# A change to a kernel

A Trainium2 kernel in Tile for eight cores. Each change is traced through the code before it is run; then its result is given, and at the end why.

## The inputs

From the reference program:

~~~python
D_MODEL = 2048
BATCH = 1
SEQ = 512
DEPTH = 1
HEAD_DIM = D_MODEL // 16
N_HEADS_MOBA = 6
N_HEADS_FOX = 6
N_HEADS_MEM = 4
W_MOBA = N_HEADS_MOBA * HEAD_DIM
W_FOX = N_HEADS_FOX * HEAD_DIM
W_MEM = N_HEADS_MEM * HEAD_DIM
MIX_WIDTH = W_MOBA + W_FOX + W_MEM
IN_WIDTH = 4 * W_MOBA + 4 * W_FOX + N_HEADS_FOX + 2 * W_MEM
N_MEM = 256
MOBA_BLOCK = 256
MOBA_TOPK = 3
MOBA_Q_CHUNK = 16
FOX_Q_BLOCK = 128
T5_BUCKETS = 32
T5_MAX_DIST = 128
EPS = 1e-6
NEG = -1e30
kernel_name = "hybrid_moba_fox_memory_parallel_heads"
_drawn_inputs = setup_float32
def setup_float32(seed: int = 0) -> dict:
    key = jax.random.key(0)
    ks = jax.random.split(key, 11)
    f32 = jnp.float32
    x = jax.random.normal(ks[0], (BATCH, SEQ, D_MODEL), f32)
    mem = jax.random.normal(ks[1], (BATCH, N_MEM, D_MODEL), f32)
    w_in = jax.random.normal(ks[2], (DEPTH, D_MODEL, IN_WIDTH), f32) * D_MODEL ** -0.5
    b_forget = 2.0 + 0.5 * jax.random.normal(ks[3], (DEPTH, N_HEADS_FOX), f32)
    w_mem_kv = jax.random.normal(ks[4], (DEPTH, D_MODEL, 2 * W_MEM), f32) * D_MODEL ** -0.5
    w_out = jax.random.normal(ks[5], (DEPTH, MIX_WIDTH, D_MODEL), f32) * MIX_WIDTH ** -0.5
    g_pre = 1.0 + 0.1 * jax.random.normal(ks[6], (DEPTH, D_MODEL), f32)
    g_post = 1.0 + 0.1 * jax.random.normal(ks[7], (DEPTH, D_MODEL), f32)
    g_mem = 1.0 + 0.1 * jax.random.normal(ks[8], (DEPTH, D_MODEL), f32)
    rel_bias = 0.5 * jax.random.normal(ks[9], (N_HEADS_MOBA, T5_BUCKETS), f32)
    return {"x": x, "mem": mem, "w_in": w_in, "b_forget": b_forget, "w_mem_kv": w_mem_kv,
            "w_out": w_out, "g_pre": g_pre, "g_post": g_post, "g_mem": g_mem,
            "rel_bias": rel_bias}
def setup_float32(seed=0):
    import zlib
    import numpy as np
    out = dict(_drawn_inputs(seed))
    spreads = {}
    factors = {'g_mem': 2.897}
    for name, (base, spread) in spreads.items():
        noise = np.random.default_rng([zlib.crc32(name.encode()), seed]).standard_normal(out[name].shape)
        drawn = base * np.exp(spread * noise) if base else spread * noise
        out[name] = jnp.asarray(drawn.astype(out[name].dtype))
    for name, factor in factors.items():
        out[name] = (out[name] * factor).astype(out[name].dtype)
    return out
def setup_inputs():
    return {k: jnp.asarray(v).astype(jnp.bfloat16) for k, v in setup_float32(0).items()}
~~~

## The kernel

This version passes the check below.

~~~python
import math
import numpy as np
import concourse.bass as bass
from concourse import mybir
from concourse.libnrt import PhysicalAddress, get_dma_mask_from_physical, logical_to_physical_core_id
BF16 = mybir.dt.bfloat16
F32 = mybir.dt.float32
ACT = mybir.ActivationFunctionType
ALU = mybir.AluOpType
S, D, DH = 512, 2048, 128
KT = D // 128
NT = S // 128
EPS = 1e-6
BIG = 1e30
SCALE = DH ** -0.5
NKEY = (256, 256, 384, 512)
GROUPS = [list(range(8))]
def input_shard_spec():
    return {}
def _bucket(d):
    n = max(d, 0)
    if n < 16:
        return n
    nf = np.float32(n)
    large = 16 + int(np.float32(np.log(nf / np.float32(16)) / np.float32(math.log(8.0))) * np.float32(16))
    return min(large, 31)
def _constants():
    import ml_dtypes
    bf = ml_dtypes.bfloat16
    ident = np.eye(128, dtype=np.float32)
    tri = np.tril(np.ones((128, 128)))
    maskd = np.where(tri > 0, 0.0, BIG)
    mask = np.zeros((128, 2, 256), np.float32)
    mask[:, 0, :128] = maskd
    mask[:, 0, 128:] = BIG
    mask[:, 1, 128:] = maskd
    selw = np.zeros((128, 136), np.float32)
    selw[np.arange(128), 8 * (np.arange(128) % 16) + 7] = 1.0
    grp = (np.arange(128)[:, None] // 8 == np.arange(128)[None, :] // 8).astype(np.float32) / D
    ncum = np.zeros((128, 256), np.float32)
    ncum[:, :128] = -np.triu(np.ones((128, 128)))
    ncum[:, 128:] = -1.0
    strip = np.zeros((33, 768), np.float32)
    for m in range(768):
        d = 511 - m
        if d < 0:
            strip[32, m] = BIG
        else:
            strip[_bucket(d), m] = -1.0
    fox = np.concatenate([mask.reshape(128, 512), ncum], axis=1).astype(bf)
    return ident.astype(bf), ident[::-1].astype(bf), fox, selw.astype(bf), grp, strip.astype(bf)
def kernel(tc, ins, outs):
    import contextlib
    nc = tc.nc
    out = outs[0]
    x, mem, w_in, w_kv, w_out = ins["x"], ins["mem"], ins["w_in"], ins["w_mem_kv"], ins["w_out"]
    g_pre, g_post, g_mem, rel_bias, b_forget = ins["g_pre"], ins["g_post"], ins["g_mem"], ins["rel_bias"], ins["b_forget"]
    id_np, flip_np, fox_np, sel_np, grp_np, strip_np = _constants()
    id_d = nc.inline_tensor(id_np, name="id_const")
    flip_d = nc.inline_tensor(flip_np, name="flip_const")
    fox_d = nc.inline_tensor(fox_np, name="fox_const")
    sel_d = nc.inline_tensor(sel_np, name="sel_const")
    grp_d = nc.inline_tensor(grp_np, name="grp_const")
    strip_d = nc.inline_tensor(strip_np, name="strip_const")
    strip_scratch = nc.dram_tensor("strip_scratch", [6, 768], BF16)
    with (
        tc.sbuf_pool(name="const", bufs=1) as const,
        tc.sbuf_pool(name="big", bufs=1) as big,
        tc.sbuf_pool(name="work", bufs=2) as work,
        tc.sbuf_pool(name="soft", bufs=4) as soft,
        tc.sbuf_pool(name="stat", bufs=4) as stat,
        tc.psum_pool(name="ps", bufs=1) as psum,
        tc.manual_schedule(),
    ):
        turn = {"t": 0, "S": 0, "P": 0, "o": 0}
        banks = {
            "t": ("t0", "t1"),
            "S": ("s0", "s1", "m0", "t1", "t0", "a2", "s1", "t1"),
            "P": ("t0", "a2", "t1", "m0", "t0", "a2", "t0", "a2"),
            "o": ("t1", "m0", "s0", "a1") + 3 * ("s0", "a1", "a0", "s1"),
        }
        def bank(kind, shape, dtype, name):
            if kind in turn:
                turn[kind] += 1
                kind = banks[kind][(turn[kind] - 1) % len(banks[kind])]
            return psum.tile(shape, dtype, name=name, tag=kind)
        ident_t = const.tile([128, 128], BF16, name="ident")
        ident = ident_t[:]
        relw = const.tile([33, 6], BF16, name="relw")
        strip_c = const.tile([33, 768], BF16, name="strip_c")
        strip_s = const.tile([6, 768], BF16, name="strip_s")
        grow = [const.tile([16, 128], BF16, name=f"grow{i}") for i in range(2)]
        gT = const.tile([128, 32], F32, name="gT")
        warm = const.tile([128, 512], BF16, name="warm")
        ones_b = const.tile([128, 128], BF16, name="ones_b")
        nhalf = const.tile([128, 2], F32, name="nhalf")
        flip_t = const.tile([128, 128], BF16, name="flip")
        flip = flip_t[:]
        fox_t = const.tile([128, 768], BF16, name="fox_c")
        mask = fox_t[:, 0:512].rearrange("p (a n) -> p a n", a=2)
        ncum = fox_t[:, 512:768]
        sel_t = const.tile([128, 136], BF16, name="selw")
        grp_t = const.tile([128, 128], F32, name="grp")
        grpf = grp_t[:]
        junk1 = const.tile([128, 1], F32, name="junk1")
        dum = const.tile([1, 64], BF16, name="dum")
        fz = const.tile([128, 2, NT], F32, name="fz")
        bfg = const.tile([128, 2], BF16, name="bfg")
        gpost = const.tile([128, 256], BF16, name="gpost")
        xres = const.tile([128, NT, 256], BF16, name="xres")
        xh = [[big.tile([128, 2, 1024], BF16, name=f"xh{h}{a}") for a in range(2)] for h in range(2)]
        wqa = big.tile([128, 8, 256], BF16, name="wqa")
        wqb = big.tile([128, 8, 256], BF16, name="wqb")
        wk = big.tile([128, KT, 256], BF16, name="wk")
        wv = big.tile([128, KT, 264], BF16, name="wv")
        wf = big.tile([128, KT, 6], BF16, name="wf")
        wg = big.tile([128, KT, 256], BF16, name="wg")
        wo = big.tile([128, 2, D], BF16, name="wo")
        mn = big.tile([128, 2, D], BF16, name="mn")
        mT = big.tile([128, KT, 256], BF16, name="mT")
        hT = big.tile([128, KT, S], BF16, name="hT")
        half = [hT[:, :, h * 256:(h + 1) * 256] for h in range(2)]
        qT = [big.tile([128, 2, 256], BF16, name=f"qT{h}") for h in range(2)]
        kT = big.tile([128, 2, S], BF16, name="kT")
        vt = [big.tile([128, 256], BF16, name=f"v{t}") for t in range(NT)]
        gate = big.tile([128, 2, S], F32, name="gate")
        yT = [big.tile([128, 2, 128], BF16, name=f"yT{t}") for t in range(NT)]
        nbias = [big.tile([128, 2, NKEY[t]], F32, name=f"nbias{t}") for t in range(NT)]
        recv = [big.tile([128, 8, 256], BF16, name=f"recv{t}") for t in range(2)] + [big.tile([128, D], BF16, name="recv2")]
        mine = big.tile([128, 256], BF16, name="mine")
        recv3 = [big.tile([128, D // 2], BF16, name=f"recv3{i}") for i in range(2)]
        fin = [big.tile([128, 8, 256], BF16, name=f"fin{t}") for t in range(NT)]
        bias_r = big.tile([128, 2, 640], BF16, name="bias_r")
        carry = big.tile([128, 2], F32, name="carry")
        rstd = big.tile([128, NT], F32, name="rstd")
        bc = big.tile([128, S], F32, name="bc")
        def ld(dst, src, **kw):
            nc.sync.dma_start(out=dst, in_=src, **kw)
        def load_x(h, a, engine, w=1024, i=0):
            c = a * 1024 + i * w
            engine.dma_start(out=xh[h][a][:, :, i * w:(i + 1) * w], in_=x[0, h * 256:(h + 1) * 256, c:c + w].rearrange("(t p) d -> p t d", p=128))
        def cols(src, col, n, k0=0, k1=KT):
            return src[0, k0 * 128:k1 * 128, bass.ds(col, n)].rearrange("(k p) c -> p k c", p=128)
        load_x(0, 0, nc.scalar, 512, 0)
        nc.scalar.dma_start(out=grow[0][:], in_=g_pre[0, :].rearrange("(k p) -> k p", p=128))
        nc.scalar.dma_start(out=ident, in_=id_d[:, :])
        load_x(0, 0, nc.scalar, 512, 1)
        load_x(0, 1, nc.scalar, 512, 0)
        nc.vector.memset(warm[:], 0.0)
        nc.vector.memset(relw[:], 1.0)
        nc.gpsimd.dma_start(out=grow[1][:], in_=g_mem[0, :].rearrange("(k p) -> k p", p=128))
        nc.gpsimd.dma_start(out=strip_c[:], in_=strip_d[:, :])
        nc.gpsimd.dma_start(out=relw[0:32, :], in_=rel_bias[:, :].rearrange("o b -> b o"), allow_slow_non_contiguous=True)
        nc.vector.memset(nhalf[:], -0.5)
        nc.vector.memset(ones_b[:], 1.0)
        nc.scalar.activation(out=junk1[:], in_=nhalf[:, 0:1], func=ACT.Exp)
        nc.gpsimd.memset(kT[:, :, 256:], 0.0)
        nc.gpsimd.memset(vt[2][:], 0.0)
        nc.gpsimd.memset(vt[3][:], 0.0)
        pw = bank("m0", [128, 512], F32, "pw")
        for i in range(6):
            nc.tensor.matmul(pw[:], lhsT=warm[:, 0:128], rhs=warm[:], start=True, stop=True)
        pid = nc.partition_id()
        i3 = pid % 3
        m2 = pid % 2
        is_mem = (9 - pid) >> 3
        is_fox = (pid + 3) >> 3
        def within(v, hi):
            return nc.s_assert_within(v, 0, hi, skip_runtime_bounds_check_because="sum of role offsets over the eight core indices")
        qcol = within(i3 * 256 + is_mem * 6150 + is_fox * 3072, 6406)
        gcol = within(i3 * 256 + 2304 + is_mem * 4358 + is_fox * 3072, 6918)
        vcol = within(i3 * 256 + 1536 + is_fox * 3072, 5888)
        kcol = within(i3 * 256 + 768 + is_fox * 3072, 5888)
        orow = within(i3 * 256 + is_mem * 1536 + is_fox * 768, 1792)
        nc.gpsimd.dma_start(out=bfg[:], in_=b_forget[0:1, bass.ds(i3 * 2, 2)].broadcast_to([128, 2]), allow_slow_non_contiguous=True)
        load_x(0, 1, nc.sync, 512, 1)
        ld(wqa[:], cols(w_in, qcol, 256, 0, 8))
        for a in range(2):
            ld(wqb[:, 4 * a:4 * a + 4, :], cols(w_in, qcol, 256, 8 + 4 * a, 12 + 4 * a))
        ld(wf[:], w_in[0, :, 6144:6150].rearrange("(k p) c -> p k c", p=128), allow_slow_non_contiguous=True)
        nc.gpsimd.tensor_copy(wv[:, :, 256:258], wf[:, :, bass.ds(i3 * 2, 2)])
        def gains(i):
            pg0 = bank("m0", [128, 16], BF16, "pg0")
            nc.tensor.transpose(pg0[:], grow[i][:], ident[0:16, 0:16])
            nc.vector.tensor_copy(gT[:, 16 * i:16 * i + 16], pg0[:])
        def strips():
            for c, b in enumerate(("s1", "m0")):
                pstrip = bank(b, [6, 512], F32, "pstrip")
                nc.tensor.matmul(pstrip[:, :384], lhsT=relw[:], rhs=strip_c[:, c * 384:(c + 1) * 384], start=True, stop=True)
                nc.vector.tensor_copy(strip_s[:, c * 384:(c + 1) * 384], pstrip[:, :384])
        def transpose_group(src, dstT, g0, a, kk, b="t", evac=True):
            pt = bank(b, [128, 4, 256], BF16, "pt")
            for i in range(4):
                for t in range(2):
                    nc.tensor.transpose(pt[:, i, t * 128:(t + 1) * 128], src[:, t, (kk + i) * 128:(kk + i + 1) * 128], ident)
            def finish():
                for i in range(4):
                    k = a * 8 + kk + i
                    if kk:
                        nc.scalar.activation(out=dstT[:, k, :], in_=pt[:, i, :], func=ACT.Copy, scale=gT[:, g0 + k:g0 + k + 1])
                    else:
                        nc.vector.tensor_scalar(out=dstT[:, k, :], in0=pt[:, i, :], scalar1=gT[:, g0 + k:g0 + k + 1], scalar2=None, op0=ALU.mult)
            if evac:
                finish()
            return finish
        def transpose_part(src, dstT, g0, a):
            for kk in range(0, 8, 4):
                transpose_group(src, dstT, g0, a, kk)
        def mean_square_part(part, ms, a):
            junk = work.tile([128, 1024], BF16, name="junk", tag="junk", bufs=1)
            nc.scalar.activation(out=junk[:], in_=part[:, 0, :], func=ACT.Square, scale=D ** -0.5, accum_out=ms[:, a, 0:1])
            junk = work.tile([128, 1024], BF16, name="junkv", tag="junkv", bufs=1)
            nc.vector.tensor_tensor_reduce(out=junk[:], in0=part[:, 1, :], in1=part[:, 1, :], scale=1.0 / D, scalar=0.0, op0=ALU.mult, op1=ALU.add, accum_out=ms[:, a, 1:2])
        def make_rstd(ms, out):
            nc.gpsimd.tensor_tensor(out=out, in0=ms[:, 0, :], in1=ms[:, 1, :], op=ALU.add)
            nc.gpsimd.tensor_scalar(out=out, in0=out, scalar1=EPS, scalar2=None, op0=ALU.add)
            nc.gpsimd.tensor_tensor(out=out, in0=out, in1=nhalf[:], op=ALU.pow)
        def split2(src, shape, name):
            hi = stat.tile(shape, BF16, name=f"{name}_hi", tag=f"{name}_hi", bufs=2)
            nc.vector.tensor_copy(hi[:], src)
            lo = stat.tile(shape, BF16, name=f"{name}_lo", tag=f"{name}_lo", bufs=2)
            nc.vector.tensor_tensor(out=lo[:], in0=src, in1=hi[:], op=ALU.subtract)
            return hi, lo
        def make_bc(src, n, dst):
            parts = split2(src, [128, n], f"rs{n}")
            ps = bank("m0", [128, 512], F32, "psbc")
            for t in range(n):
                for i in range(2):
                    nc.tensor.matmul(ps[:, t * 128:(t + 1) * 128], lhsT=parts[i][:, t:t + 1].to_broadcast([128, 128]), rhs=ident, start=i == 0, stop=i == 1, skip_group_check=True)
            nc.scalar.copy(dst, ps[:, :n * 128])
        def wslice(w, k, h):
            if w is None:
                w, k = (wqa, k) if k < 8 else (wqb, k - 8)
            return w[:, k, h * 128:(h + 1) * 128]
        def proj_head(w, src, h, n=256, ps=None, ks=(0, KT)):
            if ps is None:
                ps = bank("a", [128, n], F32, "pproj")
            for k in range(*ks):
                nc.tensor.matmul(ps[:], lhsT=wslice(w, k, h), rhs=src[:, k, :n], start=k == 0, stop=k == KT - 1, skip_group_check=True)
            return ps
        def proj_v(src, ps, n=256):
            for a in range(2):
                for t in range(2):
                    for k in range(8 * a, 8 * a + 8):
                        nc.tensor.matmul(ps[t][:, :n], lhsT=src[:, k, t * 128:(t + 1) * 128], rhs=wv[:, k, 0:n], start=k == 0, stop=k == KT - 1)
        def evac_v(ps, t0, rs, forget=None):
            for t in range(2):
                if forget is not None:
                    nc.vector.scalar_tensor_tensor(out=forget[:, :, t0 + t], in0=ps[t][:, 256:258], scalar=rs[:, t:t + 1], in1=bfg[:], op0=ALU.mult, op1=ALU.add)
                nc.scalar.activation(out=vt[t0 + t][:], in_=ps[t][:, :256], func=ACT.Copy, scale=rs[:, t:t + 1])
        def gate_z(ps, hf, h):
            r = slice(hf * 256, (hf + 1) * 256)
            z = work.tile([128, 256], F32, name="z", tag="z", bufs=4)
            nc.vector.tensor_tensor(out=z[:], in0=ps[:], in1=bc[:, r], op=ALU.mult)
            th = work.tile([128, 256], F32, name="th", tag="th", bufs=4)
            nc.scalar.activation(out=th[:], in_=z[:], func=ACT.Tanh, scale=0.5)
            return lambda: nc.vector.scalar_tensor_tensor(out=gate[:, h, r], in0=th[:], scalar=1.0, in1=z[:], op0=ALU.add, op1=ALU.mult)
        def scores(t):
            n, hf = NKEY[t], t // 2
            ps = []
            for h in range(2):
                s = bank("S", [128, 512], F32, "s")
                q = qT[hf][:, h, (t % 2) * 128:(t % 2 + 1) * 128]
                nc.tensor.matmul(s[:, :n], lhsT=q, rhs=kT[:, h, :n], start=True, stop=True)
                sb = soft.tile([128, 512], F32, name="sb", tag="sb", bufs=2)
                nm = stat.tile([128, 1], F32, name="nm", tag="nm")
                nc.vector.tensor_tensor_reduce(out=sb[:, :n], in0=s[:, :n], in1=nbias[t][:, h, :], scale=1.0, scalar=3.0e38, op0=ALU.add, op1=ALU.min, accum_out=nm[:])
                p = soft.tile([128, 512], BF16, name="p", tag="p", bufs=4)
                sm = stat.tile([128, 1], F32, name="sm", tag="sm")
                nc.scalar.activation(out=p[:, :n], in_=sb[:, :n], func=ACT.Exp, bias=nm[:], scale=-1.0, accum_out=sm[:])
                ps.append((p, sm))
            return ps
        def normalise(t, ps):
            n = NKEY[t]
            rss, res = [], []
            for p, sm in ps:
                rs = stat.tile([128, 1], F32, name="rs", tag="rs")
                nc.vector.reciprocal(rs[:], sm[:])
                rss.append(rs)
            for (p, sm), rs in zip(ps, rss):
                pn = soft.tile([128, 512], BF16, name="pn", tag="pn")
                nc.vector.tensor_scalar(out=pn[:, :n], in0=p[:, :n], scalar1=rs[:], scalar2=None, op0=ALU.mult)
                res.append(pn)
            return res
        def p_transpose(t, pns):
            jn = NKEY[t] // 128
            pT = work.tile([128, 2, 4, 128], BF16, name="pT", tag="pT", bufs=4)
            for h in range(2):
                pt = bank("P", [128, 4, 128], BF16, "ptp")
                for j in range(jn):
                    nc.tensor.transpose(pt[:, j, :], pns[h][:, j * 128:(j + 1) * 128], ident)
                if h:
                    nc.scalar.copy(pT[:, h, :jn, :], pt[:, :jn, :])
                else:
                    nc.vector.tensor_copy(pT[:, h, :jn, :], pt[:, :jn, :])
            return pT
        def values(t, pT, b):
            o = bank(b, [128, 2, 128], F32, "pv")
            jn = NKEY[t] // 128
            for h in range(2):
                for j in range(jn):
                    nc.tensor.matmul(o[:, h, :], lhsT=vt[j][:, h * 128:(h + 1) * 128], rhs=pT[:, h, j, :], start=j == 0, stop=j == jn - 1, skip_group_check=True)
            return lambda: nc.vector.scalar_tensor_tensor(out=yT[t][:], in0=o[:], scalar=0.5, in1=gate[:, :, t * 128:(t + 1) * 128], op0=ALU.mult, op1=ALU.mult)
        def out_part(t, osb, cs, c0=0, by="VAVA"):
            for c in cs:
                ps = bank("o", [128, 512], F32, "po")
                for h in range(2):
                    nc.tensor.matmul(ps[:], lhsT=yT[t][:, h, :], rhs=wo[:, h, c * 512:(c + 1) * 512], start=h == 0, stop=h == 1)
                dst = osb[:, (c - c0) * 512:(c - c0 + 1) * 512]
                if by[c] == "A":
                    nc.scalar.copy(dst, ps[:])
                else:
                    nc.vector.tensor_copy(dst, ps[:])
        def exchange(dst, src, sem, pattern="R (S h) n -> S (R h) n", **sizes):
            inc = cc.remote_dma_broadcast_einops(dst, src, remote_sem=sem, rearrange=pattern, sizes=sizes or None)
            cc.wait_inc(sem, inc, acquire=[dst])
        def out_proj(t, by="VAVA"):
            osb = work.tile([128, D], BF16, name="osb", tag="osb")
            out_part(t, osb, range(4), 0, by)
            if t < 2:
                exchange(recv[t][:], osb[:], cc.sems[t], "R (S h) (c n) -> S (h c) R n", c=8)
            else:
                exchange(recv[t][:], osb[:], cc.sems[t])
        def sum_bank(b):
            return bank(b, [128, 256], F32, "por")
        def sum_rows(t, po, cs=range(8)):
            for c in cs:
                src = recv[t][:, c * 256:(c + 1) * 256] if t < 3 else recv3[c // 4][:, c % 4 * 256:(c % 4 + 1) * 256]
                nc.tensor.matmul(po[:], lhsT=sel_t[:, 7 - c:135 - c], rhs=src, start=c == 0, stop=c == 7)
        def finish_rows(t, dst, po):
            junk = work.tile([128, 256], BF16, name="junk2", tag="junk2", bufs=1)
            ss = stat.tile([128, 1], F32, name="ss2", tag="ss2")
            nc.scalar.activation(out=junk[:], in_=po, func=ACT.Square, accum_out=ss[:])
            og = work.tile([128, 256], F32, name="og", tag="og")
            nc.vector.tensor_tensor(out=og[:], in0=po, in1=gpost[:], op=ALU.mult)
            r2 = stat.tile([128, 1], F32, name="r2", tag="r2")
            def scale(b="t0"):
                pg = bank(b, [128, 1], F32, "pg")
                nc.tensor.matmul(pg[:], lhsT=grpf, rhs=ss[:], start=True, stop=True)
                nc.vector.tensor_scalar(out=r2[:], in0=pg[:], scalar1=EPS, scalar2=None, op0=ALU.add)
                nc.gpsimd.tensor_tensor(out=r2[:], in0=r2[:], in1=nhalf[:, 0:1], op=ALU.pow)
            def finish():
                nc.vector.scalar_tensor_tensor(out=dst, in0=og[:], scalar=r2[:], in1=xres[:, t, :], op0=ALU.mult, op1=ALU.add)
            return scale, finish
        def out_rows(t):
            return out[0, t * 128:(t + 1) * 128, :].rearrange("(r h) (c n) -> (h c) r n", r=8, c=8)
        def share(t):
            inc = cc.remote_dma_broadcast_einops(fin[t][:], mine[:], remote_sem=cc.sems[4 + t], repeat="R p f -> S p R f")
            cc.wait_inc(cc.sems[4 + t], inc, acquire=[fin[t][:]])
        def gather_store(first, ts):
            for arm in tc.SwitchCoreId([mybir.EngineType.Pool, mybir.EngineType.SP], n=512):
                rank = arm.logical % 8
                base = arm.logical - rank
                def mask_to_zero(r):
                    here = logical_to_physical_core_id(base + r, arm.node_id_4, trn_type="TRN2")
                    there = logical_to_physical_core_id(base, arm.node_id_4, trn_type="TRN2")
                    engines = get_dma_mask_from_physical(here, there)
                    while bin(engines).count("1") > 8:
                        engines &= engines - 1
                    return engines, PhysicalAddress.from_phys(there, node_id=arm.node_id_4)
                if rank:
                    dma_mask, pa = mask_to_zero(rank)
                    for t in ts:
                        cc.remote_dma(fin[t][:, rank, :], fin[t][:, 0, :], remote_sem=cc.sems[4 + t], local_sem=cc.sems[8 + t], pid=pa.pnc, routing_id=pa.rid, dma_engine_mask=dma_mask)
                        cc.wait_inc(cc.sems[8 + t], bin(dma_mask).count("1"), acquire_for_writing=[fin[t][:, 0, :]])
                else:
                    total = sum(bin(mask_to_zero(r)[0]).count("1") for r in range(1, 8))
                    if first == 0:
                        nc.sync.dma_start(out=dum[:], in_=recv3[1][0:1, 0:64])
                    for t in range(first, ts[-1] + 1):
                        if t in ts:
                            cc.wait_inc(cc.sems[4 + t], total, acquire=[fin[t][:]])
                        nc.sync.dma_start(out=out_rows(t), in_=fin[t][:])
        def bias_moba(h):
                pb = bank(f"a{h}", [128, 512], F32, "pb")
                nc.tensor.matmul(pb[:], lhsT=flip, rhs=bias_r[:, h, 0:512], start=True, stop=True)
                pb0 = bank(("m0", "t1")[h], [128, 256], F32, "pb0")
                nc.tensor.matmul(pb0[:], lhsT=flip, rhs=bias_r[:, h, 384:640], start=True, stop=True)
                nc.scalar.copy(nbias[0][:, h, :], pb0[:])
                nc.scalar.copy(nbias[1][:, h, :], pb[:, 256:512])
                nc.scalar.copy(nbias[2][:, h, :], pb[:, 128:512])
                nc.vector.tensor_copy(nbias[3][:, h, :], pb[:])
        def bias_mem():
            for t in range(NT):
                nc.gpsimd.memset(nbias[t][:, :, 0:256], 0.0)
                if NKEY[t] > 256:
                    nc.gpsimd.memset(nbias[t][:, :, 256:], BIG)
        def fox_nlf(fz):
            az = stat.tile([128, 2, NT], F32, name="az", tag="az")
            nc.vector.tensor_scalar(out=az[:], in0=fz[:], scalar1=-1.0, scalar2=None, op0=ALU.mult)
            nc.vector.tensor_tensor(out=az[:], in0=az[:], in1=fz[:], op=ALU.max)
            nc.scalar.activation(out=az[:], in_=az[:], func=ACT.Exp, scale=-1.0)
            nc.scalar.activation(out=az[:], in_=az[:], func=ACT.Ln, bias=1.0)
            nlf = stat.tile([128, 2, NT], F32, name="nlf", tag="nlf")
            nc.vector.tensor_scalar(out=nlf[:], in0=fz[:], scalar1=0.0, scalar2=None, op0=ALU.min)
            nc.vector.tensor_tensor(out=nlf[:], in0=az[:], in1=nlf[:], op=ALU.subtract)
            nc.scalar.activation(out=junk1[:], in_=nhalf[:, 0:1], func=ACT.Exp)
            return split2(nlf[:], [128, 2, NT], "nl2")
        def fox_bias(hf, parts):
            psc = bank(("m0", "t1")[hf], [128, 2, 256], F32, "psc")
            for h in range(2):
                for i in range(2):
                    for t in range(2):
                        nc.tensor.matmul(psc[:, h, t * 128:], lhsT=parts[i][:, h, 2 * hf + t:2 * hf + t + 1].to_broadcast([128, 128]), rhs=ncum[:, :256 - 128 * t], start=i == 0 and t == 0, stop=i == 1 and t == 1, skip_group_check=True)
            if hf == 0:
                nc.scalar.copy(nbias[2][:, :, 0:256], psc[:])
                nc.scalar.copy(nbias[3][:, :, 0:256], psc[:])
                nc.vector.tensor_copy(carry[:], psc[:, :, 255])
                for a in range(2):
                    for h in range(2):
                        nc.vector.tensor_tensor(out=nbias[a][:, h, :], in0=psc[:, h, :], in1=mask[:, a, :], op=ALU.add)
            else:
                for h in range(2):
                    nc.vector.scalar_tensor_tensor(out=nbias[2][:, h, 256:384], in0=psc[:, h, 0:128], scalar=carry[:, h:h + 1], in1=mask[:, 0, 0:128], op0=ALU.add, op1=ALU.add)
                    nc.vector.scalar_tensor_tensor(out=nbias[3][:, h, 256:512], in0=psc[:, h, :], scalar=carry[:, h:h + 1], in1=mask[:, 1, :], op0=ALU.add, op1=ALU.add)
        def mean_squares():
            return stat.tile([128, 2, 2], F32, name="msx", tag="msx")
        def scale_q(hf, h, src):
            nc.vector.scalar_tensor_tensor(out=qT[hf][:, h, :], in0=src[:], scalar=-SCALE, in1=bc[:, hf * 256:(hf + 1) * 256], op0=ALU.mult, op1=ALU.mult)
        ms = mean_squares()
        pq = [bank(f"a{i}", [128, 256], F32, "pproj") for i in range(2)]
        f = transpose_group(xh[0][0], half[0], 0, 0, 0, "t0", evac=False)
        gains(0)
        f()
        for i in range(1, 4):
            transpose_group(xh[0][i // 2], half[0], 0, i // 2, 4 * (i % 2), ("t0", "t1", "a2", "s0")[i])
        gains(1)
        for a in range(2):
            mean_square_part(xh[0][a], ms, a)
        for k in range(KT):
            for h in range(2):
                nc.tensor.matmul(pq[h][:], lhsT=wslice(None, k, h), rhs=half[0][:, k, :], start=k == 0, stop=k == KT - 1)
            if k == 7:
                strips()
        make_rstd(ms, rstd[:, 0:2])
        qraw = [work.tile([128, 256], F32, name=f"qraw{h}", tag=f"qraw{h}", bufs=1) for h in range(2)]
        for h in range(2):
            nc.scalar.copy(qraw[h][:], pq[h][:])
        nc.gpsimd.dma_start(out=strip_scratch[:, :], in_=strip_s[:])
        sap = strip_scratch[bass.ds(i3 * 2, 2), :]
        def load_halves(w, src, col):
            for a in range(2):
                ld(w[:, 8 * a:8 * a + 8, 0:256], cols(src, col, 256, 8 * a, 8 * a + 8))
        ld_dummy = [dum[:], id_d[0:1, 0:64]]
        pv01 = [bank(f"s{t}", [128, 512], F32, "pv01") for t in range(2)]
        rstd_m = big.tile([128, 2], F32, name="rstd_m")
        bc_m = big.tile([128, 256], F32, name="bc_m")
        with tc.If(pid >= 2) as c1:
            load_halves(wv, w_in, vcol)
            proj_v(half[0], pv01, 258)
        with c1.Else():
            for t in range(2):
                ld(mn[:, t, :], mem[0, t * 128:(t + 1) * 128, :])
            ms_m = mean_squares()
            for a in range(2):
                transpose_part(mn[:, :, a * 1024:(a + 1) * 1024], mT, 16, a)
                mean_square_part(mn[:, :, a * 1024:(a + 1) * 1024], ms_m, a)
            make_rstd(ms_m, rstd_m[:])
            bias_mem()
        load_x(1, 0, nc.sync)
        load_x(1, 1, nc.sync)
        ld(bias_r[:], bass.AP(tensor=sap.tensor, offset=sap.offset, ap=[[1, 128], [768, 2], [1, 640]]))
        ms = mean_squares()
        turn_x = 0
        for a in range(2):
            mean_square_part(xh[1][a], ms, a)
            for kk in range(0, 8, 4):
                transpose_group(xh[1][a], half[1], 0, a, kk, ("t0", "t1", "a2", "t0")[turn_x])
                turn_x += 1
        make_rstd(ms, rstd[:, 2:4])
        ld(flip, flip_d[:, :])
        ld(fox_t[:], fox_d[:, :])
        pv23 = [bank(f"a{t}", [128, 512], F32, "pv23") for t in range(2)]
        with tc.If(pid >= 2) as c1:
            load_halves(wk, w_in, kcol)
            proj_v(half[1], pv23, 258)
            evac_v(pv01, 0, rstd[:, 0:2], fz)
        with c1.Else():
            load_halves(wv, w_kv, m2 * 256 + 512)
            proj_v(mT, pv23)
        pk = [bank(f"s{h}", [128, S], F32, "pk") for h in range(2)]
        pq1 = bank("a2", [128, 2, 256], F32, "pq1")
        with tc.If(pid >= 2) as c1:
            evac_v(pv23, 2, rstd[:, 2:4], fz)
            for _ in range(2):
                ld(*ld_dummy)
            proj_head(wk, hT, 0, S, pk[0])
            make_bc(rstd[:], NT, bc[:])
            parts = fox_nlf(fz)
            for h in range(2):
                scale_q(0, h, qraw[h])
            proj_head(wk, hT, 1, S, pk[1])
            for h in range(2):
                nc.vector.tensor_tensor(out=kT[:, h, :], in0=pk[h][:], in1=bc[:], op=ALU.mult)
        with c1.Else():
            load_halves(wk, w_kv, m2 * 256)
            evac_v(pv23, 0, rstd_m)
            make_bc(rstd_m[:], 2, bc_m[:])
            for h in range(2):
                proj_head(wk, mT, h, ps=pk[h][:, 0:256])
                nc.vector.tensor_tensor(out=kT[:, h, :256], in0=pk[h][:, :256], in1=bc_m[:], op=ALU.mult)
            make_bc(rstd[:], NT, bc[:])
            for h in range(2):
                scale_q(0, h, qraw[h])
        with tc.If(pid >= 5) as c1:
            for hf in range(2):
                fox_bias(hf, parts)
        with c1.Else():
            with tc.If(pid >= 2):
                for h in range(2):
                    bias_moba(h)
        for h in range(2):
            proj_head(None, half[1], h, ps=pq1[:, h, :])
        ld(wg[:], cols(w_in, gcol, 256))
        ld(wo[:], w_out[0, bass.ds(orow, 256), :].rearrange("(h p) d -> p h d", p=128))
        ld(sel_t[:], sel_d[:, :])
        ld(grpf, grp_d[:, :])
        ld(gpost[:], g_post[0, :].rearrange("(c n) -> c n", c=8).unsqueeze(0).broadcast_to([16, 8, 256]))
        ld(xres[:], x[0, :, :].rearrange("(t r) (c n) -> t (r c) n", t=NT, c=8)[:, bass.ds(pid * 128, 128), :].rearrange("t p n -> p t n"))
        with tc.collective(replica_groups=GROUPS, shared_outs=[r[:] for r in recv + recv3] + [f[:] for f in fin], sems=12) as cc:
            p = [None] * NT
            pT = [None] * NT
            for t in range(2):
                p[t] = scores(t)
            for h in range(2):
                scale_q(1, h, pq1[:, h, :])
            for t in range(2):
                p[t] = normalise(t, p[t])
            def gate_bank(b):
                return bank(b, [128, 256], F32, "pgate")
            mul = [None] * 2
            y = [None] * NT
            g = gate_bank("a0")
            proj_head(wg, half[0], 0, ps=g)
            mul[0] = gate_z(g, 0, 0)
            g = gate_bank("a1")
            proj_head(wg, half[0], 1, ps=g, ks=(0, 12))
            for t in range(2):
                pT[t] = p_transpose(t, p[t])
            proj_head(wg, half[0], 1, ps=g, ks=(12, KT))
            mul[1] = gate_z(g, 0, 1)
            for t in range(2):
                y[t] = values(t, pT[t], ("s0", "s1")[t])
            for f in mul + y[:2]:
                f()
            p[2] = scores(2)
            g = gate_bank("a0")
            proj_head(wg, half[1], 0, ps=g, ks=(0, 10))
            out_proj(0, "VAVA")
            p[2] = normalise(2, p[2])
            p[3] = scores(3)
            proj_head(wg, half[1], 0, ps=g, ks=(10, KT))
            mul[0] = gate_z(g, 1, 0)
            pT[2] = p_transpose(2, p[2])
            g = gate_bank("m0")
            proj_head(wg, half[1], 1, ps=g)
            p[3] = normalise(3, p[3])
            mul[0]()
            acc = [xh[1][t][:].rearrange("p a n -> p (a n)").bitcast(F32) for t in range(2)]
            def add_rows(t, i):
                n = 1024 >> i
                src = acc[t] if i else recv[t][:].rearrange("p r n -> p (r n)")
                nc.vector.tensor_tensor(out=acc[t][:, :n], in0=src[:, :n], in1=src[:, n:2 * n], op=ALU.add)
            add_rows(0, 0)
            mul[1] = gate_z(g, 1, 1)
            osb = work.tile([128, D], BF16, name="osb", tag="osb")
            out_part(1, osb, range(3), 0, "AAAA")
            add_rows(0, 1)
            mul[1]()
            add_rows(0, 2)
            pT[3] = p_transpose(3, p[3])
            scale0, finish0 = finish_rows(0, mine[:], acc[0][:, :256])
            out_part(1, osb, (3,), 0, "AAAA")
            exchange(recv[1][:], osb[:], cc.sems[1], "R (S h) (c n) -> S (h c) R n", c=8)
            y[2] = values(2, pT[2], "t1")
            y[2]()
            y[3] = values(3, pT[3], "m0")
            y[3]()
            scale0()
            finish0()
            share(0)
            out_proj(2, "AAAA")
            for i in range(3):
                add_rows(1, i)
            osb3 = [w[:, 0:4, :].rearrange("p a n -> p (a n)") for w in (wqa, wqb)]
            for i in range(2):
                out_part(3, osb3[i], (2 * i, 2 * i + 1), 2 * i, "AAAA")
                exchange(recv3[i][:], osb3[i], cc.sems[(3, 8)[i]])
            fins = [f[:, 0, :] for f in fin]
            po = [sum_bank(b) for b in ("m0", "s0")]
            scale1, finish1 = finish_rows(1, fins[1], acc[1][:, :256])
            scale1("t0")
            finish1()
            sum_rows(2, po[0])
            scale2, finish2 = finish_rows(2, fins[2], po[0][:])
            gather_store(0, (1,))
            sum_rows(3, po[1], range(4))
            scale2("a2")
            finish2()
            sum_rows(3, po[1], range(4, 8))
            gather_store(2, (2,))
            scale3, finish3 = finish_rows(3, fins[3], po[1][:])
            scale3("t0")
            finish3()
            gather_store(3, (3,))
~~~

## The check

Each version is built for the chip and then run in the instruction-level simulator with its race detector on. The run must end, and the outputs must be finite and agree with the reference within bounds. A version can fail by a data race, a semaphore race, a deadlock, NaN or inf, wrong values, a read of memory that it has not written, or a refusal by the build. The simulator fills memory that was never written with NaN and refuses most reads of bytes that still belong to an earlier tile. Tile gives a tile its slot at its first write; tiles of one tag take their slots in the order in which the code first writes them, while other ready work may be reordered; a deadlock over slots is found when the kernel is built.

## Change 1, to the kernel above

~~~diff
--- before.py
+++ after.py
@@ -108,7 +108,10 @@
         bfg = const.tile([128, 2], BF16, name="bfg")
         gpost = const.tile([128, 256], BF16, name="gpost")
         xres = const.tile([128, NT, 256], BF16, name="xres")
-        xh = [[big.tile([128, 2, 1024], BF16, name=f"xh{h}{a}") for a in range(2)] for h in range(2)]
+        xh = [big.tile([128, 2, 1024], BF16, name=f"xh{a}") for a in range(2)]
+        xs = const.tile([128, 512], BF16, name="xs")
+        gB = const.tile([128, 512], BF16, name="gB")
+        hs = const.tile([128, 514], BF16, name="hs")
         wqa = big.tile([128, 8, 256], BF16, name="wqa")
         wqb = big.tile([128, 8, 256], BF16, name="wqb")
         wk = big.tile([128, KT, 256], BF16, name="wk")
@@ -118,8 +121,15 @@
         wo = big.tile([128, 2, D], BF16, name="wo")
         mn = big.tile([128, 2, D], BF16, name="mn")
         mT = big.tile([128, KT, 256], BF16, name="mT")
-        hT = big.tile([128, KT, S], BF16, name="hT")
-        half = [hT[:, :, h * 256:(h + 1) * 256] for h in range(2)]
+        hT = big.tile([128, 16, 514], BF16, name="hT")
+        def hcols(k, a=0, b=S):
+            c = slice(k % 4 * 128, k % 4 * 128 + 128)
+            if b - a == 128:
+                return hT[:, a // 32 + k // 4, c]
+            return hT[:].rearrange("p (t q) n -> p t q n", q=4)[:, a // 128:b // 128, k // 4, c]
+        def mcols(k, a=0, b=256):
+            return mT[:, k, a:b]
+        half = [lambda k, a=0, b=256: hcols(k, a, b), lambda k, a=0, b=256: hcols(k, 256 + a, 256 + b)]
         qT = [big.tile([128, 2, 256], BF16, name=f"qT{h}") for h in range(2)]
         kT = big.tile([128, 2, S], BF16, name="kT")
         vt = [big.tile([128, 256], BF16, name=f"v{t}") for t in range(NT)]
@@ -136,16 +146,16 @@
         bc = big.tile([128, S], F32, name="bc")
         def ld(dst, src, **kw):
             nc.sync.dma_start(out=dst, in_=src, **kw)
-        def load_x(h, a, engine, w=1024, i=0):
+        def load_x(a, engine, w=1024, i=0):
             c = a * 1024 + i * w
-            engine.dma_start(out=xh[h][a][:, :, i * w:(i + 1) * w], in_=x[0, h * 256:(h + 1) * 256, c:c + w].rearrange("(t p) d -> p t d", p=128))
+            engine.dma_start(out=xh[a][:, :, i * w:(i + 1) * w], in_=x[0, 0:256, c:c + w].rearrange("(t p) d -> p t d", p=128))
         def cols(src, col, n, k0=0, k1=KT):
             return src[0, k0 * 128:k1 * 128, bass.ds(col, n)].rearrange("(k p) c -> p k c", p=128)
-        load_x(0, 0, nc.scalar, 512, 0)
+        load_x(0, nc.scalar, 512, 0)
         nc.scalar.dma_start(out=grow[0][:], in_=g_pre[0, :].rearrange("(k p) -> k p", p=128))
         nc.scalar.dma_start(out=ident, in_=id_d[:, :])
-        load_x(0, 0, nc.scalar, 512, 1)
-        load_x(0, 1, nc.scalar, 512, 0)
+        load_x(0, nc.scalar, 512, 1)
+        load_x(1, nc.scalar, 512, 0)
         nc.vector.memset(warm[:], 0.0)
         nc.vector.memset(relw[:], 1.0)
         nc.gpsimd.dma_start(out=grow[1][:], in_=g_mem[0, :].rearrange("(k p) -> k p", p=128))
@@ -173,8 +183,12 @@
         kcol = within(i3 * 256 + 768 + is_fox * 3072, 5888)
         orow = within(i3 * 256 + is_mem * 1536 + is_fox * 768, 1792)
         nc.gpsimd.dma_start(out=bfg[:], in_=b_forget[0:1, bass.ds(i3 * 2, 2)].broadcast_to([128, 2]), allow_slow_non_contiguous=True)
-        load_x(0, 1, nc.sync, 512, 1)
+        load_x(1, nc.sync, 512, 1)
         ld(wqa[:], cols(w_in, qcol, 256, 0, 8))
+        xrow = within((pid >> 2) * 128 + 256, 384)
+        xcol = within((pid % 4) * 512, 1536)
+        ld(xs[:], x[0, bass.ds(xrow, 128), bass.ds(xcol, 512)])
+        nc.gpsimd.dma_start(out=gB[:], in_=g_pre[0:1, bass.ds(xcol, 512)].broadcast_to([128, 512]))
         for a in range(2):
             ld(wqb[:, 4 * a:4 * a + 4, :], cols(w_in, qcol, 256, 8 + 4 * a, 12 + 4 * a))
         ld(wf[:], w_in[0, :, 6144:6150].rearrange("(k p) c -> p k c", p=128), allow_slow_non_contiguous=True)
@@ -196,10 +210,14 @@
             def finish():
                 for i in range(4):
                     k = a * 8 + kk + i
+                    dst = dstT(k)
+                    src = pt[:, i, :]
+                    if len(dst.shape) == 3:
+                        src = src.rearrange("p (b r) -> p b r", r=128)
                     if kk:
-                        nc.scalar.activation(out=dstT[:, k, :], in_=pt[:, i, :], func=ACT.Copy, scale=gT[:, g0 + k:g0 + k + 1])
+                        nc.scalar.activation(out=dst, in_=src, func=ACT.Copy, scale=gT[:, g0 + k:g0 + k + 1])
                     else:
-                        nc.vector.tensor_scalar(out=dstT[:, k, :], in0=pt[:, i, :], scalar1=gT[:, g0 + k:g0 + k + 1], scalar2=None, op0=ALU.mult)
+                        nc.vector.tensor_scalar(out=dst, in0=src, scalar1=gT[:, g0 + k:g0 + k + 1], scalar2=None, op0=ALU.mult)
             if evac:
                 finish()
             return finish
@@ -236,13 +254,13 @@
             if ps is None:
                 ps = bank("a", [128, n], F32, "pproj")
             for k in range(*ks):
-                nc.tensor.matmul(ps[:], lhsT=wslice(w, k, h), rhs=src[:, k, :n], start=k == 0, stop=k == KT - 1, skip_group_check=True)
+                nc.tensor.matmul(ps[:], lhsT=wslice(w, k, h), rhs=src(k, 0, n), start=k == 0, stop=k == KT - 1, skip_group_check=True)
             return ps
         def proj_v(src, ps, n=256):
             for a in range(2):
                 for t in range(2):
                     for k in range(8 * a, 8 * a + 8):
-                        nc.tensor.matmul(ps[t][:, :n], lhsT=src[:, k, t * 128:(t + 1) * 128], rhs=wv[:, k, 0:n], start=k == 0, stop=k == KT - 1)
+                        nc.tensor.matmul(ps[t][:, :n], lhsT=src(k, t * 128, (t + 1) * 128), rhs=wv[:, k, 0:n], start=k == 0, stop=k == KT - 1)
         def evac_v(ps, t0, rs, forget=None):
             for t in range(2):
                 if forget is not None:
@@ -419,19 +437,35 @@
             nc.vector.scalar_tensor_tensor(out=qT[hf][:, h, :], in0=src[:], scalar=-SCALE, in1=bc[:, hf * 256:(hf + 1) * 256], op0=ALU.mult, op1=ALU.mult)
         ms = mean_squares()
         pq = [bank(f"a{i}", [128, 256], F32, "pproj") for i in range(2)]
-        f = transpose_group(xh[0][0], half[0], 0, 0, 0, "t0", evac=False)
+        f = transpose_group(xh[0], half[0], 0, 0, 0, "t0", evac=False)
         gains(0)
         f()
         for i in range(1, 4):
-            transpose_group(xh[0][i // 2], half[0], 0, i // 2, 4 * (i % 2), ("t0", "t1", "a2", "s0")[i])
+            transpose_group(xh[i // 2], half[0], 0, i // 2, 4 * (i % 2), ("t0", "t1", "a2", "s0")[i])
         gains(1)
         for a in range(2):
-            mean_square_part(xh[0][a], ms, a)
+            mean_square_part(xh[a], ms, a)
+        ssx = stat.tile([128, 1], F32, name="ssx", tag="ssx", bufs=1)
+        junk = work.tile([128, 512], BF16, name="junkx", tag="junkv", bufs=1)
+        nc.vector.tensor_tensor_reduce(out=junk[:], in0=xs[:], in1=xs[:], scale=1.0 / D, scalar=0.0, op0=ALU.mult, op1=ALU.add, accum_out=ssx[:])
+        nc.vector.tensor_copy(hs[:, 512:513], ssx[:])
+        nc.vector.tensor_tensor(out=hs[:, 513:514], in0=ssx[:], in1=hs[:, 512:513], op=ALU.subtract)
+        nc.vector.tensor_tensor(out=xs[:], in0=xs[:], in1=gB[:], op=ALU.mult)
+        def own_rows():
+            px = bank("t0", [128, 4, 128], BF16, "pxt")
+            for j in range(4):
+                nc.tensor.transpose(px[:, j, :], xs[:, j * 128:(j + 1) * 128], ident)
+            nc.vector.tensor_copy(hs[:, 0:512], px[:].rearrange("p j r -> p (j r)"))
+            with tc.collective(replica_groups=GROUPS, shared_outs=[hT[:]], sems=1, stream="rows") as ag:
+                inc = ag.remote_dma_broadcast_einops(hT[:, 8:16, :], hs[:], remote_sem=ag.sems[0], repeat="R p n -> S p R n")
+                ag.wait_inc(ag.sems[0], inc, acquire=[hT[:, 8:16, :]])
         for k in range(KT):
             for h in range(2):
-                nc.tensor.matmul(pq[h][:], lhsT=wslice(None, k, h), rhs=half[0][:, k, :], start=k == 0, stop=k == KT - 1)
+                nc.tensor.matmul(pq[h][:], lhsT=wslice(None, k, h), rhs=half[0](k), start=k == 0, stop=k == KT - 1)
             if k == 7:
                 strips()
+            if k == 11:
+                own_rows()
         make_rstd(ms, rstd[:, 0:2])
         qraw = [work.tile([128, 256], F32, name=f"qraw{h}", tag=f"qraw{h}", bufs=1) for h in range(2)]
         for h in range(2):
@@ -453,21 +487,15 @@
                 ld(mn[:, t, :], mem[0, t * 128:(t + 1) * 128, :])
             ms_m = mean_squares()
             for a in range(2):
-                transpose_part(mn[:, :, a * 1024:(a + 1) * 1024], mT, 16, a)
+                transpose_part(mn[:, :, a * 1024:(a + 1) * 1024], mcols, 16, a)
                 mean_square_part(mn[:, :, a * 1024:(a + 1) * 1024], ms_m, a)
             make_rstd(ms_m, rstd_m[:])
             bias_mem()
-        load_x(1, 0, nc.sync)
-        load_x(1, 1, nc.sync)
         ld(bias_r[:], bass.AP(tensor=sap.tensor, offset=sap.offset, ap=[[1, 128], [768, 2], [1, 640]]))
-        ms = mean_squares()
-        turn_x = 0
-        for a in range(2):
-            mean_square_part(xh[1][a], ms, a)
-            for kk in range(0, 8, 4):
-                transpose_group(xh[1][a], half[1], 0, a, kk, ("t0", "t1", "a2", "t0")[turn_x])
-                turn_x += 1
-        make_rstd(ms, rstd[:, 2:4])
+        ssq = hT[:, 8:16, 512:514].rearrange("p (t q) o -> p t q o", q=4)
+        nc.vector.tensor_reduce(out=rstd[:, 2:4], in_=ssq, axis=mybir.AxisListType.XY, op=ALU.add)
+        nc.gpsimd.tensor_scalar(out=rstd[:, 2:4], in0=rstd[:, 2:4], scalar1=EPS, scalar2=None, op0=ALU.add)
+        nc.gpsimd.tensor_tensor(out=rstd[:, 2:4], in0=rstd[:, 2:4], in1=nhalf[:], op=ALU.pow)
         ld(flip, flip_d[:, :])
         ld(fox_t[:], fox_d[:, :])
         pv23 = [bank(f"a{t}", [128, 512], F32, "pv23") for t in range(2)]
@@ -477,19 +505,19 @@
             evac_v(pv01, 0, rstd[:, 0:2], fz)
         with c1.Else():
             load_halves(wv, w_kv, m2 * 256 + 512)
-            proj_v(mT, pv23)
+            proj_v(mcols, pv23)
         pk = [bank(f"s{h}", [128, S], F32, "pk") for h in range(2)]
         pq1 = bank("a2", [128, 2, 256], F32, "pq1")
         with tc.If(pid >= 2) as c1:
             evac_v(pv23, 2, rstd[:, 2:4], fz)
             for _ in range(2):
                 ld(*ld_dummy)
-            proj_head(wk, hT, 0, S, pk[0])
+            proj_head(wk, hcols, 0, S, pk[0])
             make_bc(rstd[:], NT, bc[:])
             parts = fox_nlf(fz)
             for h in range(2):
                 scale_q(0, h, qraw[h])
-            proj_head(wk, hT, 1, S, pk[1])
+            proj_head(wk, hcols, 1, S, pk[1])
             for h in range(2):
                 nc.vector.tensor_tensor(out=kT[:, h, :], in0=pk[h][:], in1=bc[:], op=ALU.mult)
         with c1.Else():
@@ -497,7 +525,7 @@
             evac_v(pv23, 0, rstd_m)
             make_bc(rstd_m[:], 2, bc_m[:])
             for h in range(2):
-                proj_head(wk, mT, h, ps=pk[h][:, 0:256])
+                proj_head(wk, mcols, h, ps=pk[h][:, 0:256])
                 nc.vector.tensor_tensor(out=kT[:, h, :256], in0=pk[h][:, :256], in1=bc_m[:], op=ALU.mult)
             make_bc(rstd[:], NT, bc[:])
             for h in range(2):
@@ -556,7 +584,7 @@
             proj_head(wg, half[1], 1, ps=g)
             p[3] = normalise(3, p[3])
             mul[0]()
-            acc = [xh[1][t][:].rearrange("p a n -> p (a n)").bitcast(F32) for t in range(2)]
+            acc = [xh[t][:].rearrange("p a n -> p (a n)").bitcast(F32) for t in range(2)]
             def add_rows(t, i):
                 n = 1024 >> i
                 src = acc[t] if i else recv[t][:].rearrange("p r n -> p (r n)")
~~~

### Trace

1. Hunks in order.
   - `xh` shrinks from four tiles to two. `xs` [128,512], `gB` [128,512] and `hs` [128,514] are added in `const`.
   - `hT` becomes [128,16,514], with `hcols`, `mcols` and two lambdas as accessors.
   - `load_x` loses its half argument. New loads fill `xs` (sync) and `gB` (gpsimd).
   - `finish`, `proj_head` and `proj_v` call the accessors.
   - `ssx` and a `junkx` on tag `junkv` are added before the k loop, and `own_rows` (bank t0) with a one-semaphore collective on stream "rows" at k == 11.
   - The second-half loads, transposes and mean squares are removed. A `tensor_reduce` over `ssq` fills `rstd[:, 2:4]`.
   - `acc` moves to `xh[t]`.

2. Layout. For the (t q) split with q=4, slot index is 4t+q. `hcols(k, 0, 128)` gives slot 0 + k//4, and a=128, 256, 384 give 4, 8, 12 + k//4, since a//32 is 4 per tile. For k=0 the columns are 0:128 of q=0; for k=6, 256:384 of q=1; for k=15, 384:512 of q=3. The wide path takes t in `a // 128:b // 128`: 0:2 for half 0, 2:4 for half 1, 0:4 for S=512. Both paths name the same bytes.

3. Does the gathered slot match the reader? Core R loads rows `(pid >> 2) * 128 + 256` and columns `(pid % 4) * 512`, and lands in `hT[:, 8:16, :]` at index R, slot 8+R. Core 0: rows 256, columns 0, slot 8 = (t2,q0). Core 3: columns 1536, slot 11 = (t2,q3). Core 4: rows 384, columns 0, slot 12 = (t3,q0). Core 7: slot 15 = (t3,q3). The maxima 384 and 1536 equal the asserted bounds. Within a slot, `px[:, j, :]` transposes columns j*128 onward, and `hs[:, 0:512]` holds j-major, row-minor data. This is exactly `k % 4 * 128` plus row.

4. Gain. Before, the transposed value was scaled by `gT` per partition. Now `xs` is multiplied by `gB`, the g_pre slice at the same `xcol`, before transposing. Either way there is one rounding of x*g to bf16, and the transpose by identity moves bf16 uncast, so values agree. The square sum reads `xs` before the in-place multiply, and both are on vector with tracked dependencies. Its scale is 1/D.

5. Statistics. `hs[:, 512:513]` holds the bf16 high part and 513 the remainder, as in `split2`. Partition p is row p of the tile, and the broadcast preserves p. `ssq` is [128,2,4,2]; XY reduces q and the hi/lo pair and leaves [128,2] for `rstd[:, 2:4]`, an fp32 output. EPS and the power -0.5 follow. Four quarters each scaled by 1/D sum to the mean square. The two remaining `make_rstd` calls are rows 0:2 and memory, so every `rstd` column has a writer before `make_bc(rstd[:], NT, bc[:])`.

6. Is anything unwritten read? `hs` is written in full: 0:512, 512, 513. `hT[:, 0:8, 512:514]` is never written, but `hcols` ends at column 512 and `ssq` starts at slot 8. Slots 0:8 are filled by the four `transpose_group` calls, 16 values of k each covering both tiles. Slots 8:16 are filled by all eight ranks and taken by `ag.wait_inc(ag.sems[0], inc, acquire=[hT[:, 8:16, :]])`, ahead of `ssq` and every half[1] read. No gap remains.

7. Elementwise shapes in `finish`: pt[:, i, :] is [128,256]; for `hcols` the destination is [128,2,128] and the source is rearranged to the same. For `mcols` it stays two-dimensional. Matmul sees `rhs` as [128,2,128] or [128,4,128] against `ps[:]` of [128,256] or [128,512]. Element counts match, partition stepping is dim 0 only, and 512 fp32 fits one bank. Later dims are plain element steps, which the Trainium skill's SBUF page allows. Whether the builder wants equal rank is not in the printed lines.

8. PSUM. `px` is 4*128 bf16 = 1024 B in t0. Its prior holder, the first `pt`, was evacuated by `f()`. The open groups are in a0 and a1; the transposes touch t0 only. The Trainium skill's PSUM page says clearing covers the bank × quadrants written, so the partial sums in a0 and a1 survive. `strips` uses s1 and m0. Next, pv01 takes s0 and s1, after group 3's s0 tile was read. The `"t"` rotation never counted the removed explicit calls, so its order is unchanged.

9. Cross-core ordering. `hT` is declared in `shared_outs`, and slots 8:16 have no earlier local access. Could a core skip the exchange? `own_rows` is outside every If, so all eight enter it. Could a cycle arise? The data of a core's send need `xs`, `gB`, ident and its own transposes at k == 11; none of these waits on a peer. Matmuls k=12..15 touch slots 0:8, and even if held behind the collective they would only wait for sends that precede them everywhere. The source `hs` is never rewritten, so late sends read stable bytes. The second collective comes after all first-half reads. How `stream="rows"` keeps handshakes apart is not printed.

10. Removed loads: the waits that went with `xh[1]` covered only those tiles. `acc` now overlays `xh[0]` and `xh[1]`; each holds 2048 bf16 = 1024 fp32, and `add_rows(0, 0)` writes 0:1024. Their readers (transposes and mean squares) are earlier and on tracked tiles. The If/Else sync loads remain two against two in each pair.

11. Space and slots. Two 4096 B tiles go; 1024 + 1024 + 1028 + 64 + 4 B arrive. `junkx` is smaller than the tag's 1024-element slot, and the previous `junkv` holder ended with its reduce. `ssx` is allocated once.

12. Engine legality: the pow and add on gpsimd read SBUF; the vector copy of `px` has one PSUM input and an SBUF output; the hi/lo subtract mixes fp32 and bf16 within SBUF. All start at partition 0, and offset 512 bf16 is 1024 B, aligned.

13. Weighing: no certain fault appears. The riskiest access is the remote write into `hT[:, 8:16, :]`, closed by the `ag.wait_inc` acquire over those slots and by unconditional entry on all cores. What stays open is the builder's view of the matmul ranks and the second collective stream. The forecast is a pass.

Verdict before the run: it passes the check (chance of passing: 73 in 100).

### Result

The version passed the check.

## Why change 1 passed

A near version produced NaN or inf:

~~~text
concourse.bass_interp.WorkerFailure: Worker process crashed during simulation: 2 (exit code 1), 8 (exit code 1)
Worker 2 raised bass_rust.NonfiniteError: hs_138 has 1 nan elements, 0.0015199416342412452%
(The other workers' errors are in this exception's `raised`, and on stderr.)
~~~

From that version to this one:

~~~diff
--- before.py
+++ after.py
@@ -446,6 +446,9 @@
         for a in range(2):
             mean_square_part(xh[a], ms, a)
+        ssx = stat.tile([128, 1], F32, name="ssx", tag="ssx", bufs=1)
         junk = work.tile([128, 512], BF16, name="junkx", tag="junkv", bufs=1)
-        nc.vector.tensor_tensor_reduce(out=junk[:], in0=xs[:], in1=xs[:], scale=1.0 / D, scalar=0.0, op0=ALU.mult, op1=ALU.add, accum_out=hs[:, 512:514].bitcast(F32))
+        nc.vector.tensor_tensor_reduce(out=junk[:], in0=xs[:], in1=xs[:], scale=1.0 / D, scalar=0.0, op0=ALU.mult, op1=ALU.add, accum_out=ssx[:])
+        nc.vector.tensor_copy(hs[:, 512:513], ssx[:])
+        nc.vector.tensor_tensor(out=hs[:, 513:514], in0=ssx[:], in1=hs[:, 512:513], op=ALU.subtract)
         nc.vector.tensor_tensor(out=xs[:], in0=xs[:], in1=gB[:], op=ALU.mult)
         def own_rows():
@@ -490,6 +493,6 @@
             bias_mem()
         ld(bias_r[:], bass.AP(tensor=sap.tensor, offset=sap.offset, ap=[[1, 128], [768, 2], [1, 640]]))
-        ssq = hT[:, 8:16, 512:514].bitcast(F32).rearrange("p (t q) o -> p t (q o)", q=4)
-        nc.vector.tensor_reduce(out=rstd[:, 2:4], in_=ssq, axis=mybir.AxisListType.X, op=ALU.add)
+        ssq = hT[:, 8:16, 512:514].rearrange("p (t q) o -> p t q o", q=4)
+        nc.vector.tensor_reduce(out=rstd[:, 2:4], in_=ssq, axis=mybir.AxisListType.XY, op=ALU.add)
         nc.gpsimd.tensor_scalar(out=rstd[:, 2:4], in0=rstd[:, 2:4], scalar1=EPS, scalar2=None, op0=ALU.add)
         nc.gpsimd.tensor_tensor(out=rstd[:, 2:4], in0=rstd[:, 2:4], in1=nhalf[:], op=ALU.pow)
~~~

The riskiest spot is the square sum travelling inside a bf16 tile. In the near version `accum_out=hs[:, 512:514].bitcast(F32)` laid one fp32 over two bf16 columns. The upper half of such a word is a plausible bf16 value. The lower half is arbitrary mantissa bits, and when its bits 14 to 7 are all ones and bits 6 to 0 are not all zero, it reads as a bf16 NaN.

The message reports `hs_138 has 1 nan elements, 0.0015199416342412452%`. One in 128 × 514 = 65,792 is that percentage, so one half-word on worker 2 tripped it; worker 8 crashed too. The element's column is not named. The repair changes only what columns 512 and 513 hold, and a NaN upper half would mean a sum that is itself NaN or inf, which the passing version would carry too, so it is the low half. The read that met it is likely the broadcast of `hs[:]`.

The percentage counts bf16 elements, so finiteness is tested in the tile's bf16 type, whatever the bits mean as fp32. Here `ssx` holds the fp32 sum, `nc.vector.tensor_copy(hs[:, 512:513], ssx[:])` stores a rounded part, and the `subtract` stores the remainder. Both are ordinary finite bf16 numbers, and `AxisListType.XY` adds the pair back over the four quarters.

A byte copy read back through `bitcast(F32)` should restore the fp32 word on a chip; not run.

The trace in hindsight. The forecast was right. Steps 5 and 6 decided it: every `hs` column has a writer, and the reduction of hi and lo recovers the sum up to the rounding of lo to bf16. Why the sum is split rather than bit-packed was never asked.

Step 9 is false in "comes after all first-half reads": inside the second collective `proj_head(wg, half[0], 0, ps=g)` and its head-1 calls still read the first half. They read slots 0:8, while the gather writes 8:16, so nothing breaks.

The pass settles step 7's doubt over matmul operand rank and step 9's doubt over `stream="rows"`, both of which rested on unprinted builder behaviour, for the build and simulator only.

To carry over. When a change carries fp32 statistics inside a bf16 buffer, check whether each half-word is finite as bf16 wherever the buffer is read under its own type; a rounded part plus remainder stays finite where raw bits may not.
